# A change to a kernel

A Trainium2 kernel in Tile. Each change is traced through the code before it is run; then its result is given, and at the end why.

## The inputs

From the reference program:

~~~python
D_MODEL = 2048
BATCH = 1
SEQ = 256
DEPTH = 1
D_MIX = D_MODEL
D_LRU = D_MIX // 2
D_RET = D_MIX - D_LRU
LRU_BLOCKS = 8
LRU_BLOCK_W = D_LRU // LRU_BLOCKS
CONV_W = 4
LRU_C = 8.0
RET_HEADS = 8
RET_HD = D_RET // RET_HEADS
CHUNK = 128
ROPE_BASE = 10000.0
D_FF = ((8 * D_MODEL + 3 * 256 - 1) // (3 * 256)) * 256
EPS = 1e-6
SPLITS = (D_LRU, 2 * D_LRU, 2 * D_LRU + D_RET, 2 * D_LRU + 2 * D_RET, 2 * D_LRU + 3 * D_RET)
D_IN = 2 * D_LRU + 4 * D_RET
kernel_name = "hymba_rglru_retention_hybrid"
_drawn_inputs = setup_inputs
def setup_inputs(seed: int = 0) -> dict:
    key = jax.random.key(seed)
    ks = jax.random.split(key, 20)
    f32 = jnp.float32
    def nrm(k, shape, scale):
        return jax.random.normal(k, shape, f32) * scale
    u = jax.random.uniform(ks[8], (DEPTH, D_LRU), f32, 0.9, 0.999)
    s = u ** (1.0 / LRU_C)
    lru_lambda = jnp.log(s) - jnp.log1p(-s)
    return {
        "x": nrm(ks[0], (BATCH, SEQ, D_MODEL), 1.0),
        "ln1_w": 1.0 + nrm(ks[1], (DEPTH, D_MODEL), 0.02),
        "w_in": nrm(ks[2], (DEPTH, D_MODEL, D_IN), D_MODEL ** -0.5),
        "conv_w": nrm(ks[3], (DEPTH, CONV_W, D_LRU), CONV_W ** -0.5),
        "conv_b": nrm(ks[4], (DEPTH, D_LRU), 0.01),
        "gate_a_w": nrm(ks[5], (DEPTH, LRU_BLOCKS, LRU_BLOCK_W, LRU_BLOCK_W), LRU_BLOCK_W ** -0.5),
        "gate_a_b": nrm(ks[6], (DEPTH, D_LRU), 0.01),
        "gate_x_w": nrm(ks[7], (DEPTH, LRU_BLOCKS, LRU_BLOCK_W, LRU_BLOCK_W), LRU_BLOCK_W ** -0.5),
        "gate_x_b": nrm(ks[9], (DEPTH, D_LRU), 0.01),
        "lru_lambda": lru_lambda,
        "ret_gn_w": 1.0 + nrm(ks[10], (DEPTH, D_RET), 0.02),
        "w_out": nrm(ks[11], (DEPTH, D_MIX, D_MODEL), D_MIX ** -0.5),
        "ln2_w": 1.0 + nrm(ks[12], (DEPTH, D_MODEL), 0.02),
        "w_ffn_gate": nrm(ks[13], (DEPTH, D_MODEL, D_FF), D_MODEL ** -0.5),
        "w_ffn_up": nrm(ks[14], (DEPTH, D_MODEL, D_FF), D_MODEL ** -0.5),
        "w_ffn_down": nrm(ks[15], (DEPTH, D_FF, D_MODEL), D_FF ** -0.5),
        "final_norm_w": 1.0 + nrm(ks[16], (D_MODEL,), 0.02),
    }
def setup_inputs(seed=0):
    import zlib
    import numpy as np
    out = dict(_drawn_inputs(seed))
    spreads = {}
    factors = {'ln1_w': 2.929,
     'conv_b': 9.048,
     'gate_a_b': 64.0,
     'gate_x_b': 64.0,
     'ret_gn_w': 6.952,
     'ln2_w': 4.275,
     'final_norm_w': 8.456}
    for name, (base, spread) in spreads.items():
        noise = np.random.default_rng([zlib.crc32(name.encode()), seed]).standard_normal(out[name].shape)
        drawn = base * np.exp(spread * noise) if base else spread * noise
        out[name] = __import__('jax').numpy.asarray(drawn.astype(out[name].dtype))
    for name, factor in factors.items():
        out[name] = (out[name] * factor).astype(out[name].dtype)
    return out
~~~

## The kernel

This version passes the check below.

~~~python
import math
from contextlib import ExitStack
import concourse.bass as bass
import concourse.tile as tile
from concourse import mybir
from concourse._compat import with_exitstack
F32 = mybir.dt.float32
F32R = mybir.dt.float32r
AF = mybir.ActivationFunctionType
ALU = mybir.AluOpType
PSUM = bass.MemoryType.PSUM
P = 128
D = 2048
S = 256
KT = D // P
DFF = 5632
FT = DFF // P
NLRU = 8
NH = 8
EPS = 1e-6
TINY = 1e-30
C_LN1, C_LN2, C_CW, C_CB, C_BA, C_BX, C_LAM, C_GN = 0, 16, 32, 64, 72, 80, 88, 96
N_SMALL = 104
SUMMED = 2
@with_exitstack
def tile_hymba_layer(ctx: ExitStack, tc: tile.TileContext, A: dict, out: bass.AP):
    nc = tc.nc
    v, act, pool, pe = nc.vector, nc.scalar, nc.gpsimd, nc.tensor
    cpool = ctx.enter_context(tc.tile_pool(name="consts", bufs=1))
    apool = ctx.enter_context(tc.tile_pool(name="acts", bufs=58))
    xpool = ctx.enter_context(tc.tile_pool(name="resid", bufs=10))
    rpool = ctx.enter_context(tc.tile_pool(name="raw", bufs=5))
    wpool = ctx.enter_context(tc.tile_pool(name="split", bufs=4))
    tpool = ctx.enter_context(tc.tile_pool(name="tmp", bufs=8))
    epool = ctx.enter_context(tc.tile_pool(name="conv", bufs=2))
    pmm = ctx.enter_context(tc.tile_pool(name="pmm", bufs=4, space=PSUM))
    paux = ctx.enter_context(tc.tile_pool(name="paux", bufs=4, space=PSUM))
    counter = [0]
    def nm(s):
        counter[0] += 1
        return f"{s}_{counter[0]}"
    def act_tile(name, dt=F32):
        return apool.tile([P, 512], dt, tag="act", name=nm(name))
    def tmp(name):
        return tpool.tile([P, S], F32, tag="tmp", name=nm(name))
    def bank(name):
        return pmm.tile([P, 512], F32, tag="mm", name=nm(name))
    def aux(name):
        return paux.tile([P, 512], F32, tag="aux", name=nm(name))
    xt = []
    for i in range(KT // 2):
        xt.append(xpool.tile([P, 512], F32, tag="xh", name=f"x_{i}"))
    small = cpool.tile([P, N_SMALL], F32, name="small")
    def xs(k):
        return xt[k // 2][:, (k % 2) * S : (k % 2) * S + S]
    ident = cpool.tile([P, P], F32, name="ident")
    ones = cpool.tile([P, P], F32, name="ones")
    eps_t = cpool.tile([P, 1], F32, name="eps_t")
    v.memset(ones, 1.0)
    v.memset(eps_t, EPS)
    warm = cpool.tile([P, 1], F32, name="warm")
    act.activation(out=warm, in_=eps_t, func=AF.Tanh)
    ps_warm = aux("warm")
    for _ in range(9):
        pe.matmul(ps_warm[:, :P], ones, ones, start=True, stop=True)
    def col(c):
        return small[:, c : c + 1]
    def split(dst_h, dst_l, src):
        act.copy(out=dst_h, in_=src)
        v.tensor_tensor(out=dst_l, in0=src, in1=dst_h.bitcast(F32), op=ALU.subtract)
    class Unit:
        def __init__(self, src, pieces=1, before=None, after=None):
            self.src, self.pieces, self.before, self.after = src, pieces, before, after
            self.h, self.l = [], []
        def load(self, j):
            raw = rpool.tile([P, 1024], F32, tag="raw", name=nm("raw"))
            h = wpool.tile([P, 1024], F32R, tag="wh", name=nm("wh"))
            l = wpool.tile([P, 1024], F32R, tag="wl", name=nm("wl"))
            n = 1024 // self.pieces
            for p in range(self.pieces):
                o = p * n
                nc.sync.dma_start(out=raw[:, o : o + n], in_=self.src[:, j * 1024 + o : j * 1024 + o + n])
                if self.before:
                    self.before(j * self.pieces + p)
            for p in range(self.pieces):
                o = p * n
                split(h[:, o : o + n], l[:, o : o + n], raw[:, o : o + n])
                if self.after:
                    self.after(j * self.pieces + p)
            self.h.append(h)
            self.l.append(l)
        def part(self, k, w, c0, cw):
            o = k * w + c0
            j, o = o // 1024, o % 1024
            return self.h[j][:, o : o + cw], self.l[j][:, o : o + cw]
    halfway = []
    program = []
    def mm_fm(ps, wh, wl, hl, first, last):
        pe.matmul(ps, wh, hl, start=first, stop=False)
        pe.matmul(ps[:, :S], wl, hl[:, :S], start=False, stop=last)
    def mm_fm1(ps, wh, wl, hl, first, last):
        pe.matmul(ps, wh, hl[:, :S], start=first, stop=False)
        pe.matmul(ps, wh, hl[:, S:], start=False, stop=False)
        pe.matmul(ps, wl, hl[:, :S], start=False, stop=last)
    def mm_tm(ps, hl, t, wh, wl, first, last):
        if isinstance(hl, tuple):
            h, l, o = hl
            ah, al = h[:, o + t * P : o + t * P + P], l[:, o + t * P : o + t * P + P]
        else:
            ah, al = hl[:, t * P : t * P + P], hl[:, S + t * P : S + t * P + P]
        pe.matmul(ps, ah, wh, start=first, stop=False)
        pe.matmul(ps, ah, wl, start=False, stop=False)
        pe.matmul(ps, al, wh, start=False, stop=last)
    def halves(ps, dst):
        act.copy(out=dst, in_=ps[:, S : 2 * S])
        v.tensor_tensor(out=dst, in0=ps[:, :S], in1=dst, op=ALU.add)
    def fm_tile(unit, acts, order, post, one=False, room=bank):
        def run():
            ps = room("fm")
            for n, k in enumerate(order):
                if n == 8 and halfway:
                    halfway.pop()()
                wh, wl = unit.part(k, P, 0, P)
                if one:
                    mm_fm1(ps[:, :S], wh, wl, acts[k], n == 0, n == len(order) - 1)
                else:
                    mm_fm(ps, wh, wl, acts[k], n == 0, n == len(order) - 1)
            post(ps)
        program.append(([unit], run))
    def tm_block(units, acts, post, together=1, split=()):
        pieces = [(0, 0, 512)] + [(1, c0, cw) for c0, cw in split or [(0, 512)]]
        ps = {}
        def mm(unit, i, k, piece):
            t, c0, cw = piece
            wh, wl = unit.part(k, 512, c0, cw)
            first, last = i == 0 and k == 0, i == len(units) - 1 and k == 3
            mm_tm(ps[piece][:, c0 : c0 + cw], acts(4 * i + k), t, wh, wl, first, last)
        def chunk(first, group):
            def run():
                if first == 0:
                    for piece in pieces:
                        ps[piece] = bank("tm")
                its = [(unit, first + n, k) for n, unit in enumerate(group) for k in range(4)]
                if first + len(group) < len(units):
                    for it in its:
                        for piece in pieces:
                            mm(*it, piece)
                    return
                for piece in pieces:
                    for it in its:
                        mm(*it, piece)
                    t, c0, cw = piece
                    post(t, ps[piece], c0, cw)
            return run
        n = len(units) - together
        for i in range(n):
            program.append(([units[i]], chunk(i, [units[i]])))
        program.append((units[n:], chunk(n, units[n:])))
    later = []
    def defer(steps, f):
        later.append([steps, f])
    def tick():
        due = []
        for e in later:
            e[0] -= 1
        due = [e for e in later if e[0] <= 0]
        for e in due:
            later.remove(e)
        for e in due:
            e[1]()
    def rsqrt_small(dst, var, scale, n):
        t0 = cpool.tile([P, n], F32, name=nm("rs0"))
        t1 = cpool.tile([P, n], F32, name=nm("rs1"))
        act.activation(out=t1, in_=var, func=AF.Sqrt, scale=scale, bias=eps_t)
        v.tensor_scalar(out=t0, in0=var, scalar1=scale, scalar2=EPS, op0=ALU.mult, op1=ALU.add)
        v.reciprocal(out=t1, in_=t1)
        v.tensor_tensor(out=t0, in0=t0, in1=t1, op=ALU.mult)
        v.tensor_tensor(out=t0, in0=t0, in1=t1, op=ALU.mult)
        v.tensor_scalar(out=t0, in0=t0, scalar1=-0.5, scalar2=1.5, op0=ALU.mult, op1=ALU.add)
        v.tensor_tensor(out=dst, in0=t0, in1=t1, op=ALU.mult)
    def rms_scale(sumsq, r_tok, r_bc, then=None):
        ps = aux("rms")
        for t in range(2):
            pe.matmul(ps[:, 2 * t : 2 * t + 2], sumsq[:, t * P : t * P + P], ones[:, 0:2], start=True, stop=True)
        rsqrt_small(r_tok, ps[:, 0:4:2], 1.0 / D, 2)
        dg = tmp("diag")
        for t in range(2):
            v.tensor_scalar(
                out=dg[:, t * P : t * P + P], in0=ident, scalar1=r_tok[:, t : t + 1], scalar2=None, op0=ALU.mult
            )
        def spread():
            ps2 = aux("rmsb")
            pe.matmul(ps2[:, :S], ones, dg, start=True, stop=True)
            act.copy(out=r_bc, in_=ps2[:, :S])
            if then:
                then()
        halfway.append(spread)
    r1_tok = cpool.tile([P, 2], F32, name="r1_tok")
    r1 = cpool.tile([P, S], F32, name="r1")
    r2_tok = cpool.tile([P, 2], F32, name="r2_tok")
    sumsq = cpool.tile([P, 512], F32, name="sumsq")
    u = [None] * KT
    def make_u(k):
        hl = act_tile("u", F32R)
        act.activation(out=hl[:, :S], in_=xs(k), func=AF.Copy, scale=col(C_LN1 + k))
        v.scalar_tensor_tensor(
            out=hl[:, S:], in0=xs(k), scalar=col(C_LN1 + k), in1=hl[:, :S].bitcast(F32),
            op0=ALU.mult, op1=ALU.subtract,
        )
        u[k] = hl
        if k == 1:
            act.activation(out=sumsq, in_=xt[0], func=AF.Square)
        elif k % 2:
            sq = act_tile("sq")
            act.activation(out=sq, in_=xt[k // 2], func=AF.Square)
            pool.tensor_tensor(out=sumsq, in0=sumsq, in1=sq, op=ALU.add)
        if k == KT - 1:
            pool.tensor_tensor(out=sumsq[:, :S], in0=sumsq[:, :S], in1=sumsq[:, S:], op=ALU.add)
    gw = [None] * 4
    c2 = cpool.tile([P, NLRU], F32, name="c2")
    xcs = [None] * NLRU
    xc = [None] * 4
    tt = [None] * 4
    iu = [None] * 4
    hs = [None] * 4
    def pair(lst, n, name):
        if lst[n // 2] is None:
            lst[n // 2] = act_tile(name)
        return lst[n // 2][:, (n % 2) * S : (n % 2) * S + S]
    def load_gates():
        for i in range(4):
            raw = act_tile("gw")
            nc.sync.dma_start(out=raw, in_=A["gates"][i])
            gw[i] = (act_tile("gh", F32R), act_tile("gl", F32R))
            split(gw[i][0], gw[i][1], raw)
    def lru_decay():
        lam = small[:, C_LAM : C_LAM + NLRU]
        n8 = [P, NLRU]
        al, e, q, s, p = (cpool.tile(n8, F32, name=nm("lam")) for _ in range(5))
        v.scalar_tensor_tensor(out=al, in0=lam, scalar=-1.0, in1=lam, op0=ALU.mult, op1=ALU.max)
        act.activation(out=e, in_=al, func=AF.Tanh, scale=1.0 / 16.0)
        v.tensor_scalar(out=q, in0=e, scalar1=1.0, scalar2=None, op0=ALU.add)
        v.reciprocal(out=q, in_=q)
        v.scalar_tensor_tensor(out=e, in0=e, scalar=1.0, in1=q, op0=ALU.subtract, op1=ALU.mult)
        for _ in range(3):
            v.tensor_tensor(out=e, in0=e, in1=e, op=ALU.mult)
        v.tensor_scalar(out=q, in0=e, scalar1=2.0, scalar2=None, op0=ALU.add)
        v.reciprocal(out=q, in_=q)
        v.tensor_tensor(out=q, in0=q, in1=e, op=ALU.mult)
        v.tensor_tensor(out=s, in0=q, in1=q, op=ALU.mult)
        v.tensor_scalar(out=p, in0=s, scalar1=1.0 / 19.0, scalar2=None, op0=ALU.mult)
        for m in range(8, 0, -1):
            v.scalar_tensor_tensor(out=p, in0=p, scalar=1.0 / (2 * m + 1), in1=s, op0=ALU.add, op1=ALU.mult)
        v.scalar_tensor_tensor(out=p, in0=p, scalar=1.0, in1=q, op0=ALU.add, op1=ALU.mult)
        v.tensor_scalar(out=al, in0=lam, scalar1=-1.0, scalar2=0.0, op0=ALU.mult, op1=ALU.max)
        v.scalar_tensor_tensor(out=p, in0=p, scalar=2.0, in1=al, op0=ALU.mult, op1=ALU.add)
        v.tensor_scalar(out=c2, in0=p, scalar1=4.0, scalar2=None, op0=ALU.mult)
    def lru_in(n, ps):
        xe = epool.tile([P, 260], F32, tag="xe", name=nm("xe"))
        pool.memset(xe[:, 0:3], 0.0)
        v.tensor_tensor(out=xe[:, 3 : 3 + S], in0=ps[:, :S], in1=r1, op=ALU.mult)
        c = pair(xc, n, "xc")
        act.activation(out=c, in_=xe[:, 0:S], func=AF.Identity, scale=col(C_CW + n), bias=col(C_CB + n))
        for tap in range(1, 4):
            v.scalar_tensor_tensor(
                out=c, in0=xe[:, tap : tap + S], scalar=col(C_CW + 8 * tap + n), in1=c, op0=ALU.mult, op1=ALU.add
            )
        xcs[n] = act_tile("xcs", F32R)
        split(xcs[n][:, :S], xcs[n][:, S:], c)
    def lru_gate(n):
        c = pair(xc, n, "xc")
        ps = aux("gate")
        for g in range(2):
            wh, wl = (w[:, (n % 2) * 256 + g * P : (n % 2) * 256 + g * P + P] for w in gw[n // 2])
            mm_fm1(ps[:, g * S : g * S + S], wh, wl, xcs[n], True, True)
        r, i = tmp("r"), tmp("i")
        act.activation(out=r, in_=ps[:, :S], func=AF.Sigmoid, bias=col(C_BA + n))
        act.activation(out=i, in_=ps[:, S:], func=AF.Sigmoid, bias=col(C_BX + n))
        t = pair(tt, n, "tt")
        act.activation(out=t, in_=r, func=AF.Tanh, scale=c2[:, n : n + 1])
        v.tensor_scalar(out=t, in0=t, scalar1=TINY, scalar2=None, op0=ALU.max)
        pool.tensor_tensor(out=pair(iu, n, "iu"), in0=i, in1=c, op=ALU.mult)
    root = [None] * 4
    def lru_roots():
        for i in range(4):
            root[i] = act_tile("root")
            act.activation(out=root[i], in_=tt[i], func=AF.Sqrt)
    def lru_scan(n):
        t, s = pair(tt, n, "tt"), pair(root, n, "root")
        p, a, b = tmp("p"), tmp("a"), tmp("b")
        v.scalar_tensor_tensor(out=p, in0=t, scalar=1.0, in1=s, op0=ALU.add, op1=ALU.mult)
        v.reciprocal(out=p, in_=p)
        v.scalar_tensor_tensor(out=a, in0=t, scalar=1.0, in1=s, op0=ALU.subtract, op1=ALU.mult)
        v.scalar_tensor_tensor(out=a, in0=a, scalar=-1.0, in1=p, op0=ALU.mult, op1=ALU.mult)
        act.activation(out=b, in_=s, func=AF.Square)
        v.tensor_tensor(out=b, in0=b, in1=t, op=ALU.add)
        v.tensor_tensor(out=b, in0=b, in1=p, op=ALU.mult)
        v.tensor_tensor(out=b, in0=b, in1=pair(iu, n, "iu"), op=ALU.mult)
        v.tensor_tensor_scan(out=pair(hs, n, "hs"), data0=a, data1=b, initial=0.0, op0=ALU.mult, op1=ALU.add)
    y = [None] * KT
    def lru_out(n, ps):
        g, q = tmp("g"), tmp("q")
        v.tensor_tensor(out=g, in0=ps[:, :S], in1=r1, op=ALU.mult)
        act.activation(out=q, in_=g, func=AF.Square, scale=math.sqrt(0.044715))
        v.scalar_tensor_tensor(out=q, in0=q, scalar=1.0, in1=g, op0=ALU.add, op1=ALU.mult)
        act.activation(out=q, in_=q, func=AF.Tanh, scale=math.sqrt(2.0 / math.pi))
        v.scalar_tensor_tensor(out=g, in0=q, scalar=1.0, in1=g, op0=ALU.add, op1=ALU.mult)
        v.scalar_tensor_tensor(out=g, in0=g, scalar=0.5, in1=pair(hs, n, "hs"), op0=ALU.mult, op1=ALU.mult)
        hl = act_tile("y", F32R)
        split(hl[:, :S], hl[:, S:], g)
        y[n] = hl
    trig = [None]
    cr = cpool.tile([P, S], F32, name="cr")
    sr = cpool.tile([P, S], F32, name="sr")
    decay = [None] * NH
    qk = {}
    vv = [None] * 4
    sg = [None] * 4
    oo = [None] * 4
    def load_ret():
        for h in range(NH):
            decay[h] = act_tile("decay")
            pool.dma_start(out=decay[h][:, :384], in_=A["decay"][h])
    def rope_tables():
        pool.tensor_tensor(out=cr, in0=trig[0][:, :S], in1=r1, op=ALU.mult)
        pool.tensor_tensor(out=sr, in0=trig[0][:, S:], in1=r1, op=ALU.mult)
    half = {}
    def qk_half(which, j, e, ps):
        t = tmp("qk")
        halves(ps, t)
        half[(which, j, e)] = t
        if e == 1:
            a, b = half.pop((which, j, 0)), t
            o = act_tile("rope")
            m, n = tmp("m"), tmp("n")
            pool.tensor_tensor(out=m, in0=b, in1=sr, op=ALU.mult)
            pool.tensor_tensor(out=n, in0=a, in1=sr, op=ALU.mult)
            v.tensor_tensor(out=a, in0=a, in1=cr, op=ALU.mult)
            v.tensor_tensor(out=b, in0=b, in1=cr, op=ALU.mult)
            for g in range(2):
                rows, cs = slice(64 * g, 64 * g + 64), slice(S * g, S * g + S)
                v.tensor_tensor(out=o[0:64, cs], in0=a[rows, :], in1=m[rows, :], op=ALU.subtract)
                v.tensor_tensor(out=o[64:128, cs], in0=b[rows, :], in1=n[rows, :], op=ALU.add)
            qk[(which, j)] = o
    def v_out(c, t, ps):
        vv[2 * t + c] = act_tile("v")
        act.activation(out=vv[2 * t + c], in_=ps, func=AF.Copy, scale=r1_tok[:, t : t + 1])
    def rg_out(c, t, ps):
        g, s = act_tile("rg"), act_tile("sg")
        act.activation(out=g, in_=ps, func=AF.Copy, scale=r1_tok[:, t : t + 1])
        act.activation(out=s, in_=g, func=AF.Tanh, scale=0.5)
        v.scalar_tensor_tensor(out=s, in0=s, scalar=1.0, in1=g, op0=ALU.add, op1=ALU.mult)
        sg[2 * t + c] = s
    def head(h):
        cs = slice(S * (h % 2), S * (h % 2) + S)
        q, k = qk[("q", h // 2)][:, cs], qk[("k", h // 2)][:, cs]
        ps = aux("sc")
        pe.matmul(ps[:, 0:S], k[:, 0:P], q, start=True, stop=True)
        pe.matmul(ps[:, S : S + P], k[:, P:S], q[:, P:S], start=True, stop=True)
        sc = act_tile("sc")
        v.tensor_tensor(out=sc[:, :384], in0=ps[:, :384], in1=decay[h][:, :384], op=ALU.mult)
        def pv():
            c, o = h // 4, (h % 4) * P
            po = aux("pv")
            v0, v1 = vv[c][:, o : o + P], vv[2 + c][:, o : o + P]
            pe.matmul(po[:, 0:P], sc[:, 0:P], v0, start=True, stop=True)
            pe.matmul(po[:, P : 2 * P], sc[:, P : 2 * P], v0, start=True, stop=False)
            pe.matmul(po[:, P : 2 * P], sc[:, 2 * P : 3 * P], v1, start=False, stop=True)
            for t in range(2):
                if oo[2 * t + c] is None:
                    oo[2 * t + c] = act_tile("o")
                act.copy(out=oo[2 * t + c][:, o : o + P], in_=po[:, t * P : t * P + P])
        defer(1, pv)
    mv = cpool.tile([P, 16, 2], F32, name="mv")
    gr = cpool.tile([P, 16], F32, name="gr")
    gnh = cpool.tile([P, NH], F32, name="gnh")
    def group_norm():
        for t in range(2):
            for h in range(NH):
                o = oo[2 * t + h // 4][:, (h % 4) * P : (h % 4) * P + P]
                st = epool.tile([P, 6], F32, tag="st", name=nm("st"))
                v.bn_stats(out=st, in_=o)
                v.bn_aggr(out=mv[:, 8 * t + h, :], in_=st)
        rsqrt_small(gr, mv[:, :, 1], 1.0, 16)
        v.tensor_scalar(out=gnh, in0=small[:, C_GN : C_GN + NH], scalar1=0.5, scalar2=None, op0=ALU.mult)
    def group_norm_apply(i):
        t, c = i % 2, i // 2
        for h in range(4 * c, 4 * c + 4):
            o = oo[2 * t + c][:, (h % 4) * P : (h % 4) * P + P]
            n = 8 * t + h
            pool.tensor_scalar(
                out=o, in0=o, scalar1=mv[:, n, 0:1], scalar2=gr[:, n : n + 1], op0=ALU.subtract, op1=ALU.mult
            )
        o = oo[2 * t + c]
        pool.tensor_tensor(out=o, in0=o, in1=sg[2 * t + c], op=ALU.mult)
    def ret_y(h):
        ps = aux("yt")
        for t in range(2):
            o = oo[2 * t + h // 4][:, (h % 4) * P : (h % 4) * P + P]
            pe.transpose(ps[:, t * P : t * P + P], o, ident)
        hl = act_tile("y", F32R)
        g = gnh[:, h : h + 1]
        act.activation(out=hl[:, :S], in_=ps[:, :S], func=AF.Copy, scale=g)
        v.scalar_tensor_tensor(
            out=hl[:, S:], in0=ps[:, :S], scalar=g, in1=hl[:, :S].bitcast(F32), op0=ALU.mult, op1=ALU.subtract
        )
        y[NLRU + h] = hl
    hh = [None] * (KT // 2)
    hf = [None]
    class Left:
        names = ("a11", "a21", "a12", "a22", "s1", "s2", "s3", "s4")
        def __init__(self, f, sums):
            self.h, self.l = [act_tile("ah", F32R)], [act_tile("al", F32R)]
            split(self.h[0], self.l[0], f)
            if sums:
                a11, a21, a12, a22 = (f[:, n * P : n * P + P] for n in range(4))
                g = act_tile("s")
                s1, s2, s3, s4 = (g[:, n * P : n * P + P] for n in range(4))
                v.tensor_tensor(out=s1, in0=a22, in1=a21, op=ALU.subtract)
                v.tensor_tensor(out=s2, in0=a11, in1=s1, op=ALU.add)
                v.tensor_tensor(out=s3, in0=a11, in1=a21, op=ALU.subtract)
                v.tensor_tensor(out=s4, in0=a12, in1=s2, op=ALU.subtract)
                self.h.append(act_tile("sh", F32R))
                self.l.append(act_tile("sl", F32R))
                split(self.h[1], self.l[1], g)
        def __getitem__(self, which):
            n = self.names.index(which)
            o = n % 4 * P
            return self.h[n // 4][:, o : o + P], self.l[n // 4][:, o : o + P]
    def out_post(f, ps):
        x = xs(f)
        if f < KT - 2:
            t = act_tile("op")[:, :S]
            halves(ps, t)
            v.tensor_tensor(out=x, in0=x, in1=t, op=ALU.add)
        else:
            v.tensor_tensor(out=x, in0=ps[:, :S], in1=x, op=ALU.add)
        if f % 2 == 0:
            hf[0] = act_tile("hf")
        act.activation(out=hf[0][:, (f % 2) * S : (f % 2) * S + S], in_=x, func=AF.Copy, scale=col(C_LN2 + f))
        if f % 2:
            hh[f // 2] = Left(hf[0], f // 2 < SUMMED)
        sq = sumsq[:, :S] if f == 0 else act_tile("sq")[:, :S]
        act.activation(out=sq, in_=x, func=AF.Square)
        if f:
            v.tensor_tensor(out=sumsq[:, :S], in0=sumsq[:, :S], in1=sq, op=ALU.add)
    r2_half = cpool.tile([P, 2], F32, name="r2_half")
    r2_sq = cpool.tile([P, 2], F32, name="r2_sq")
    def norm2():
        ps = bank("rms")
        for t in range(2):
            pe.matmul(ps[:, 2 * t : 2 * t + 2], sumsq[:, t * P : t * P + P], ones[:, 0:2], start=True, stop=True)
        rsqrt_small(r2_tok, ps[:, 0:4:2], 1.0 / D, 2)
        v.tensor_scalar(out=r2_half, in0=r2_tok, scalar1=0.5, scalar2=None, op0=ALU.mult)
        v.tensor_tensor(out=r2_sq, in0=r2_half, in1=r2_tok, op=ALU.mult)
    htok = {}
    def resid_tok(cb):
        for t in range(2):
            ps = bank("ht")
            for i in range(4):
                pe.transpose(ps[:, i * P : i * P + P], xs(4 * cb + i)[:, t * P : t * P + P], ident)
            htok[(cb, t)] = xpool.tile([P, 512], F32, tag="xh", name=nm("htok"))
            act.copy(out=htok[(cb, t)], in_=ps)
    NB = DFF // 512
    ff = [None] * (FT // 2)
    ffh = [None] * (FT // 2)
    ffl = [None] * (FT // 2)
    class Quad:
        def __init__(self, j, i):
            self.src, self.sums = A["w_gu"][j * (KT // 2) + i], i < SUMMED
            self.parts = {}
        def cut(self, names, raw):
            h, l = (wpool.tile([P, 1024], F32R, tag=g, name=nm(g)) for g in ("wh", "wl"))
            split(h, l, raw)
            for n, name in enumerate(names):
                self.parts[name] = h[:, n * 512 : n * 512 + 512], l[:, n * 512 : n * 512 + 512]
        def load(self, half):
            r = rpool.tile([P, 1024], F32, tag="raw", name=nm("raw"))
            nc.sync.dma_start(out=r, in_=self.src[:, half * 1024 : half * 1024 + 1024])
            if not self.sums:
                self.cut(("b22", "b21") if half else ("b11", "b12"), r)
                return
            if half == 0:
                self.ra = r
                self.parts["b11"] = act_tile("bh", F32R), act_tile("bl", F32R)
                split(*self.parts["b11"], r[:, :512])
                return
            b11, b12, b22, b21 = self.ra[:, :512], self.ra[:, 512:], r[:, :512], r[:, 512:]
            ta, tb = (rpool.tile([P, 1024], F32, tag="raw", name=nm("sum")) for _ in range(2))
            t1, t2, t3, t4 = ta[:, :512], ta[:, 512:], tb[:, :512], tb[:, 512:]
            v.tensor_tensor(out=t1, in0=b11, in1=b12, op=ALU.add)
            v.tensor_tensor(out=t2, in0=t1, in1=b22, op=ALU.add)
            self.cut(("t1", "t2"), ta)
            v.tensor_tensor(out=t3, in0=b12, in1=b22, op=ALU.add)
            v.tensor_tensor(out=t4, in0=t2, in1=b21, op=ALU.add)
            self.cut(("t3", "t4"), tb)
            self.cut(("b22", "b21"), r)
    EIGHT = (
        ("c11", "a11", "b11"), ("c11", "a12", "b21"), ("c21", "a21", "b11"), ("c21", "a22", "b21"),
        ("c12", "a11", "b12"), ("c12", "a12", "b22"), ("c22", "a21", "b12"), ("c22", "a22", "b22"),
    )
    SEVEN = (
        ("p1", "a11", "b11"), ("p5", "s1", "t1"), ("p6", "s2", "t2"), ("p7", "s3", "t3"),
        ("c11", "a12", "b21"), ("c21", "a22", "t4"), ("c12", "s4", "b22"),
    )
    def ffn_block(j):
        quads = [Quad(j, i) for i in range(KT // 2)]
        todo = [(i, p) for i, q in enumerate(quads) for p in (SEVEN if q.sums else EIGHT)]
        firsts, lasts = {}, {}
        for n, (i, (c, _, _)) in enumerate(todo):
            firsts.setdefault(c, n)
            lasts[c] = n
        ps, at = {}, [0]
        post = ffn_post(j, ps)
        def step(i):
            def run():
                while at[0] < len(todo) and todo[at[0]][0] == i:
                    n, (c, a, b) = at[0], todo[at[0]][1]
                    if firsts[c] == n:
                        ps[c] = (bank if c[0] == "p" else aux)(c)
                    (ah, al), (bh, bl) = hh[i][a], quads[i].parts[b]
                    pe.matmul(ps[c], ah, bh, start=firsts[c] == n, stop=False)
                    pe.matmul(ps[c], ah, bl, start=False, stop=False)
                    pe.matmul(ps[c], al, bh, start=False, stop=lasts[c] == n)
                    if lasts[c] == n:
                        post(c)
                    at[0] += 1
                if j == 0 and i == SUMMED:
                    norm2()
                if j == 0 and i > 3:
                    resid_tok(i - 4)
            return run
        for i, q in enumerate(quads):
            program.append(([q], step(i)))
    def ffn_post(j, ps):
        part = {}
        def other(c, name, a, b, op=ALU.subtract):
            part[c] = act_tile(name)
            v.tensor_tensor(out=part[c], in0=a, in1=b, op=op)
        def gated(t):
            g, u, th = part["c21" if t else "c11"], part["c22" if t else "c12"], act_tile("th")
            act.activation(out=th, in_=g, func=AF.Tanh, scale=r2_half[:, t : t + 1])
            v.scalar_tensor_tensor(out=g, in0=th, scalar=1.0, in1=g, op0=ALU.add, op1=ALU.mult)
            v.scalar_tensor_tensor(out=g, in0=u, scalar=r2_sq[:, t : t + 1], in1=g, op0=ALU.mult, op1=ALU.mult)
        def turn(b):
            pt = bank("ft")
            for c in range(2):
                for t, g in enumerate((part["c11"], part["c21"])):
                    o = c * S + t * P
                    pe.transpose(pt[:, o : o + P], g[:, (2 * b + c) * P : (2 * b + c) * P + P], ident)
            ff[2 * j + b] = act_tile("ff")
            act.copy(out=ff[2 * j + b], in_=pt)
        def post(c):
            if c == "p1":
                part["c11"] = act_tile("c11")
                act.copy(out=part["c11"], in_=ps[c])
            elif c == "p7":
                n = act_tile("n")
                v.tensor_tensor(out=n, in0=ps["p6"], in1=part["c11"], op=ALU.subtract)
                other("c12", "c12", n, ps["p5"])
                other("c21", "c21", n, ps["p7"])
                other("c22", "c22", part["c21"], ps["p5"])
            elif c in ("c11", "c12", "c22"):
                v.tensor_tensor(out=part[c], in0=ps[c], in1=part[c], op=ALU.add)
            elif c == "c21":
                v.tensor_tensor(out=part[c], in0=ps[c], in1=part[c], op=ALU.subtract)
            if c == "c12":
                gated(0)
            if c == "c22":
                gated(1)
                defer(3, lambda: turn(0))
                defer(4, lambda: turn(1))
        return post
    def ff_split(p):
        ffh[p], ffl[p] = act_tile("ffh", F32R), act_tile("ffl", F32R)
        split(ffh[p], ffl[p], ff[p])
    fw = [None] * 4
    def load_fw():
        for c in range(4):
            fw[c] = act_tile("fw")
            nc.sync.dma_start(out=fw[c], in_=A["final_norm_w"][c * 512 : c * 512 + 512].partition_broadcast(P))
    ssq = cpool.tile([P, 2, 5], F32, name="ssq")
    pre = cpool.tile([P, 2], F32, name="pre")
    m3 = cpool.tile([P, 2], F32, name="m3")
    r3 = cpool.tile([P, 2], F32, name="r3")
    def down_post(cb, t, ps, c0, cw):
        h = htok[(cb, t)][:, c0 : c0 + cw]
        n = cb + (c0 > 0)
        v.tensor_tensor(out=h, in0=ps[:, c0 : c0 + cw], in1=h, op=ALU.add)
        j = act_tile("junk")
        act.activation(out=j[:, :cw], in_=h, func=AF.Square, accum_out=ssq[:, t, n : n + 1])
        if c0 + cw < 512 or cb < 3:
            pool.tensor_tensor(out=h, in0=h, in1=fw[cb][:, c0 : c0 + cw], op=ALU.mult)
            if (cb, t) == (2, 0):
                act.activation(out=warm, in_=ssq[:, t, n : n + 1], func=AF.Sqrt)
            if n == 2 + t:
                p = pre[:, t : t + 1]
                v.tensor_reduce(out=p, in_=ssq[:, t, : n + 1], axis=mybir.AxisListType.X, op=ALU.add)
                v.tensor_scalar(out=p, in0=p, scalar1=1.0 / D, scalar2=EPS, op0=ALU.mult, op1=ALU.add)
            return
        q, r, w = ssq[:, t, n : n + 1], r3[:, t : t + 1], m3[:, t : t + 1]
        act.activation(out=r, in_=q, func=AF.Sqrt, scale=1.0 / D, bias=pre[:, t : t + 1])
        v.tensor_scalar(out=w, in0=q, scalar1=1.0 / D, scalar2=pre[:, t : t + 1], op0=ALU.mult, op1=ALU.add)
        v.reciprocal(out=r, in_=r)
        v.tensor_scalar(out=w, in0=w, scalar1=-0.5, scalar2=r, op0=ALU.mult, op1=ALU.mult)
        v.tensor_scalar(out=w, in0=w, scalar1=r, scalar2=1.5, op0=ALU.mult, op1=ALU.add)
        v.tensor_scalar(out=r, in0=w, scalar1=r, scalar2=None, op0=ALU.mult)
        rows = out[t * P : t * P + P, :]
        for c in (0, 1, 3, 2):
            z = htok[(c, t)]
            if c == 3:
                v.scalar_tensor_tensor(
                    out=h, in0=h, scalar=r, in1=fw[cb][:, c0 : c0 + cw], op0=ALU.mult, op1=ALU.mult
                )
                if c0:
                    v.tensor_scalar(out=z[:, :c0], in0=z[:, :c0], scalar1=r, scalar2=None, op0=ALU.mult)
            elif c == 2 and t == 0:
                pool.tensor_scalar(out=z, in0=z, scalar1=r, scalar2=None, op0=ALU.mult)
            elif c == 1:
                act.activation(out=z, in_=z, func=AF.Copy, scale=r)
            else:
                v.tensor_scalar(out=z, in0=z, scalar1=r, scalar2=None, op0=ALU.mult)
            (act if c % 2 and t else nc.sync).dma_start(out=rows[:, c * 512 : c * 512 + 512], in_=z)
    def load_x(k):
        if k == 0:
            nc.sync.dma_start(out=small, in_=A["small"])
        if k < 2:
            nc.sync.dma_start(out=xt[0][:, k * S : k * S + S], in_=A["x"][0][:, k * S : k * S + S])
        elif k % 2 == 0:
            nc.sync.dma_start(out=xt[k // 2], in_=A["x"][k // 2])
    g0 = [
        Unit(A["w_lx0"][i], 2, lambda k, i=i: load_x(4 * i + k), lambda k, i=i: make_u(4 * i + k)) for i in range(4)
    ]
    g0_ps = []
    def group0(i):
        def run():
            if i == 0:
                for _ in range(4):
                    g0_ps.append(bank("g0"))
            for k in range(4):
                a = u[4 * i + k]
                for p in range(3):
                    for f in range(4):
                        wh, wl = g0[i].part(k, 512, f * P, P)
                        pe.matmul(
                            g0_ps[f][:, :S], (wh, wh, wl)[p], a[:, S:] if p == 1 else a[:, :S],
                            start=i == 0 and k == 0 and p == 0, stop=i == 3 and k == 3 and p == 2,
                        )
                if i == 3 and k == 2:
                    rms_scale(sumsq[:, :S], r1_tok, r1, then)
            if i == 1:
                nc.sync.dma_start(out=ident, in_=A["ident"])
            if i == 3:
                load_gates()
                trig[0] = act_tile("trig")
                nc.sync.dma_start(out=trig[0], in_=A["trig"])
        def then():
            for n in range(4):
                lru_in(n, g0_ps[n])
                defer(5 + n, lambda n=n: lru_gate(n))
            lru_decay()
        return run
    for i in range(4):
        program.append(([g0[i]], group0(i)))
    for n in range(4, NLRU):
        def post(ps, n=n):
            defer(1, lambda: lru_in(n, ps))
            defer(9, lambda: lru_gate(n))
            if n == NLRU - 1:
                defer(10, lru_roots)
                for m in range(NLRU):
                    defer((12, 15, 18, 20, 22, 24, 26, 28)[m], lambda m=m: lru_scan(m))
        fm_tile(Unit(A["w_lx1"][n - 4]), u, range(KT), post, one=True, room=aux if n < 6 else bank)
    first = [True]
    for which in ("k", "q"):
        for j in range(4):
            for e in range(2):
                def post(ps, which=which, j=j, e=e):
                    if first[0]:
                        rope_tables()
                        first[0] = False
                    if (which, j, e) == ("q", 1, 0):
                        load_ret()
                    qk_half(which, j, e, ps)
                fm_tile(Unit(A["w_" + which][2 * j + e]), u, range(KT), post)
    for c in range(2):
        tm_block([Unit(A["w_v"][4 * c + i]) for i in range(4)], lambda k: u[k], lambda t, ps, c0, cw, c=c: v_out(c, t, ps))
    for c in range(2):
        def post(t, ps, c0, cw, c=c):
            rg_out(c, t, ps)
            if t == 1 and c == 1:
                defer(2, group_norm)
                for i in range(4):
                    defer(2, lambda i=i: group_norm_apply(i))
                for h in range(NH):
                    defer(7 + h // 4, lambda h=h: ret_y(h))
        tm_block([Unit(A["w_rg"][4 * c + i]) for i in range(4)], lambda k: u[k], post)
    head_at = len(program) - 8
    for n in range(NLRU):
        fm_tile(Unit(A["w_lg"][n]), u, range(KT), lambda ps, n=n: lru_out(n, ps), one=True)
    order = list(range(6)) + list(range(NLRU, KT)) + [6, 7]
    for f in range(KT):
        fm_tile(Unit(A["w_out"][f]), y, order, lambda ps, f=f: out_post(f, ps), one=f >= KT - 2)
    for j in range(NB):
        ffn_block(j)
    for cb in range(4):
        if cb == 0:
            program.append(([], load_fw))
        units = [
            Unit(A["w_down"][11 * cb + i], 1, (lambda k, i=i: ff_split(2 * i + k)) if cb == 0 else None)
            for i in range(11)
        ]
        tm_block(
            units, lambda k: (ffh[k // 2], ffl[k // 2], (k % 2) * S),
            lambda t, ps, c0, cw, cb=cb: down_post(cb, t, ps, c0, cw),
            together=2 if cb == 3 else 1, split=[(0, 256), (256, 256)] if cb == 3 else (),
        )
    AHEAD = 3
    loads = [(un, j) for units, _ in program for un in units for j in range(2)]
    done, need = 0, 0
    for step, (units, run) in enumerate(program):
        need += 2 * len(units)
        while done < min(len(loads), need + AHEAD):
            un, j = loads[done]
            un.load(j)
            done += 1
        if head_at <= step < head_at + NH:
            head(step - head_at)
        run()
        tick()
    while later:
        tick()
def _fm(w, np):
    k, n = w.shape
    return w.reshape(k // P, P, n // P, P).transpose(2, 1, 0, 3).reshape(n // P, P, k)
def _tm(w, np):
    k, n = w.shape
    a = w.reshape(k // 512, 4, P, n // 512, 512).transpose(3, 0, 2, 1, 4)
    return a.reshape(n // 512 * (k // 512), P, 2048)
def _quads(left, right, np):
    k, n = left.shape
    a, b = (w.reshape(k // 256, 2, P, n // 512, 512).transpose(3, 0, 1, 2, 4) for w in (left, right))
    q = np.stack([a[:, :, 0], b[:, :, 0], b[:, :, 1], a[:, :, 1]], axis=3)
    return q.reshape(n // 512 * (k // 256), P, 2048)
def _rope_order(np):
    idx = []
    for j in range(NH // 2):
        for e in range(2):
            for h in (2 * j, 2 * j + 1):
                idx.extend(range(h * P + 64 * e, h * P + 64 * e + 64))
    return np.array(idx)
def kernel(**inputs):
    import numpy as np
    import concourse.bacc as bacc
    from concourse.bass_utils import run_bass_kernel_spmd
    f32 = np.float32
    g = {k: np.asarray(a) for k, a in inputs.items()}
    w_in = g["w_in"][0]
    seg = [w_in[:, i * 1024 : i * 1024 + 1024] for i in range(6)]
    rope = _rope_order(np)
    def cols(a):
        return a.reshape(-1, P).T
    arrays = {
        "x": g["x"][0].T.reshape(KT // 2, 2, P, S).transpose(0, 2, 1, 3).reshape(KT // 2, P, 512),
        "small": np.concatenate(
            [
                cols(g["ln1_w"][0]), cols(g["ln2_w"][0]), cols(g["conv_w"][0].reshape(-1)), cols(g["conv_b"][0]),
                cols(g["gate_a_b"][0]), cols(g["gate_x_b"][0]), cols(g["lru_lambda"][0]), cols(g["ret_gn_w"][0]),
            ],
            axis=1,
        ),
        "gates": np.stack([g["gate_a_w"][0], g["gate_x_w"][0]], axis=1)
        .reshape(4, 2, 2, P, P).transpose(0, 3, 1, 2, 4).reshape(4, P, 512),
        "w_lx0": _tm(seg[0][:, :512], np),
        "w_lx1": _fm(seg[0][:, 512:], np),
        "w_lg": _fm(seg[1], np),
        "w_q": _fm(seg[2][:, rope], np),
        "w_k": _fm(seg[3][:, rope], np),
        "w_v": _tm(seg[4], np),
        "w_rg": _tm(seg[5], np),
        "w_out": _fm(g["w_out"][0], np),
        "w_gu": _quads(g["w_ffn_gate"][0], g["w_ffn_up"][0], np),
        "w_down": _tm(g["w_ffn_down"][0], np),
        "final_norm_w": g["final_norm_w"],
    }
    pos = np.arange(S, dtype=f32)
    inv = (f32(10000.0) ** (-np.arange(0, P, 2, dtype=f32) / f32(P))).astype(f32)
    ang = (pos[:, None] * inv[None, :]).astype(f32)
    trig = np.concatenate([np.cos(ang).T, np.sin(ang).T], axis=1).astype(f32)
    arrays["trig"] = np.concatenate([trig, trig], axis=0)
    lg = np.log1p(-np.exp2(-5.0 - np.arange(NH, dtype=np.float64)))
    i, j = np.arange(S)[None, :], np.arange(P)[:, None]
    dec = np.where(i >= j, np.exp(lg[:, None, None] * np.maximum(i - j, 0)), 0.0) * P**-0.5
    arrays["decay"] = np.concatenate([dec, dec[:, :, :P]], axis=2).astype(f32)
    arrays["ident"] = np.eye(P, dtype=f32)
    nc = bacc.Bacc("TRN2", target_bir_lowering=False, num_devices=1)
    feed, aps = {}, {}
    for name, a in arrays.items():
        a = np.ascontiguousarray(a)
        feed[f"in_{name}"] = a
        aps[name] = nc.dram_tensor(f"in_{name}", a.shape, mybir.dt.from_np(a.dtype), kind="ExternalInput").ap()
    out = nc.dram_tensor("out", (S, D), F32, kind="ExternalOutput").ap()
    with tile.TileContext(nc, schedule_with_timeline_sim=True) as tc:
        tile_hymba_layer(tc, aps, out)
    r = run_bass_kernel_spmd(nc, [feed], core_ids=[0])
    return r.results[0]["out"].reshape(1, S, D)
~~~

## The check

Each version is built for the chip and then run in the instruction-level simulator with its race detector on. The run must end, and the outputs must be finite and agree with the reference within bounds. A version can fail by a data race, a semaphore race, a deadlock, NaN or inf, wrong values, a read of memory that it has not written, or a refusal by the build. The simulator fills memory that was never written with NaN and refuses most reads of bytes that still belong to an earlier tile. Tile gives a tile its slot at its first write; tiles of one tag take their slots in the order in which the code first writes them, while other ready work may be reordered; a deadlock over slots is found when the kernel is built.

## Change 1, to the kernel above

~~~diff
--- before.py
+++ after.py
@@ -22,6 +22,7 @@
 C_LN1, C_LN2, C_CW, C_CB, C_BA, C_BX, C_LAM, C_GN = 0, 16, 32, 64, 72, 80, 88, 96
 N_SMALL = 104
 SUMMED = 2
+SUMMED_DOWN = 5
 @with_exitstack
 def tile_hymba_layer(ctx: ExitStack, tc: tile.TileContext, A: dict, out: bass.AP):
     nc = tc.nc
@@ -31,8 +32,10 @@
     xpool = ctx.enter_context(tc.tile_pool(name="resid", bufs=10))
     rpool = ctx.enter_context(tc.tile_pool(name="raw", bufs=5))
     wpool = ctx.enter_context(tc.tile_pool(name="split", bufs=4))
-    tpool = ctx.enter_context(tc.tile_pool(name="tmp", bufs=8))
-    epool = ctx.enter_context(tc.tile_pool(name="conv", bufs=2))
+    early = ctx.enter_context(ExitStack())
+    epool = early.enter_context(tc.tile_pool(name="conv", bufs=2))
+    tpool = early.enter_context(tc.tile_pool(name="tmp", bufs=8))
+    late = []
     pmm = ctx.enter_context(tc.tile_pool(name="pmm", bufs=4, space=PSUM))
     paux = ctx.enter_context(tc.tile_pool(name="paux", bufs=4, space=PSUM))
     counter = [0]
@@ -41,6 +44,8 @@
         return f"{s}_{counter[0]}"
     def act_tile(name, dt=F32):
         return apool.tile([P, 512], dt, tag="act", name=nm(name))
+    def late_tile(name, dt=F32):
+        return late[0].tile([P, 512], dt, tag="late", name=nm(name))
     def tmp(name):
         return tpool.tile([P, S], F32, tag="tmp", name=nm(name))
     def bank(name):
@@ -463,11 +468,9 @@
             act.copy(out=htok[(cb, t)], in_=ps)
     NB = DFF // 512
     ff = [None] * (FT // 2)
-    ffh = [None] * (FT // 2)
-    ffl = [None] * (FT // 2)
     class Quad:
-        def __init__(self, j, i):
-            self.src, self.sums = A["w_gu"][j * (KT // 2) + i], i < SUMMED
+        def __init__(self, src, sums, before=None):
+            self.src, self.sums, self.before = src, sums, before
             self.parts = {}
         def cut(self, names, raw):
             h, l = (wpool.tile([P, 1024], F32R, tag=g, name=nm(g)) for g in ("wh", "wl"))
@@ -477,6 +480,8 @@
         def load(self, half):
             r = rpool.tile([P, 1024], F32, tag="raw", name=nm("raw"))
             nc.sync.dma_start(out=r, in_=self.src[:, half * 1024 : half * 1024 + 1024])
+            if half == 0 and self.before:
+                self.before()
             if not self.sums:
                 self.cut(("b22", "b21") if half else ("b11", "b12"), r)
                 return
@@ -503,35 +508,47 @@
         ("p1", "a11", "b11"), ("p5", "s1", "t1"), ("p6", "s2", "t2"), ("p7", "s3", "t3"),
         ("c11", "a12", "b21"), ("c21", "a22", "t4"), ("c12", "s4", "b22"),
     )
-    def ffn_block(j):
-        quads = [Quad(j, i) for i in range(KT // 2)]
-        todo = [(i, p) for i, q in enumerate(quads) for p in (SEVEN if q.sums else EIGHT)]
+    def block(quads, lefts, post, ps, tail=(), after=None):
+        n = len(quads) - (2 if tail else 0)
+        todo = [(i, c, a, b, 0, 512) for i, q in enumerate(quads[:n]) for c, a, b in (SEVEN if q.sums else EIGHT)]
+        for c, c0, cw in tail:
+            todo += [(n, c, a, b, c0, cw, i) for i in range(n, len(quads)) for o, a, b in EIGHT if o == c[:3]]
         firsts, lasts = {}, {}
-        for n, (i, (c, _, _)) in enumerate(todo):
-            firsts.setdefault(c, n)
-            lasts[c] = n
-        ps, at = {}, [0]
-        post = ffn_post(j, ps)
+        for m, (_, c, *_) in enumerate(todo):
+            firsts.setdefault(c, m)
+            lasts[c] = m
+        at = [0]
         def step(i):
             def run():
                 while at[0] < len(todo) and todo[at[0]][0] == i:
-                    n, (c, a, b) = at[0], todo[at[0]][1]
-                    if firsts[c] == n:
-                        ps[c] = (bank if c[0] == "p" else aux)(c)
-                    (ah, al), (bh, bl) = hh[i][a], quads[i].parts[b]
-                    pe.matmul(ps[c], ah, bh, start=firsts[c] == n, stop=False)
-                    pe.matmul(ps[c], ah, bl, start=False, stop=False)
-                    pe.matmul(ps[c], al, bh, start=False, stop=lasts[c] == n)
-                    if lasts[c] == n:
+                    m, (_, c, a, b, c0, cw, *q) = at[0], todo[at[0]]
+                    if firsts[c] == m:
+                        ps[c] = (aux if c in ("c11", "c12", "c21", "c22") else bank)(c)
+                    q = q[0] if q else i
+                    (ah, al), (bh, bl) = lefts[q][a], (t[:, c0 : c0 + cw] for t in quads[q].parts[b])
+                    p, last = ps[c][:, c0 : c0 + cw], lasts[c] == m
+                    pe.matmul(p, ah, bh, start=firsts[c] == m, stop=False)
+                    pe.matmul(p, ah, bl, start=False, stop=False)
+                    pe.matmul(p, al, bh, start=False, stop=last)
+                    if last:
                         post(c)
                     at[0] += 1
-                if j == 0 and i == SUMMED:
-                    norm2()
-                if j == 0 and i > 3:
-                    resid_tok(i - 4)
+                if after:
+                    after(i)
             return run
-        for i, q in enumerate(quads):
-            program.append(([q], step(i)))
+        for i in range(n):
+            program.append(([quads[i]], step(i)))
+        if tail:
+            program.append((quads[n:], step(n)))
+    def ffn_block(j):
+        def after(i):
+            if j == 0 and i == SUMMED:
+                norm2()
+            if j == 0 and i > 3:
+                resid_tok(i - 4)
+        ps = {}
+        quads = [Quad(A["w_gu"][j * (KT // 2) + i], i < SUMMED) for i in range(KT // 2)]
+        block(quads, hh, ffn_post(j, ps), ps, after=after)
     def ffn_post(j, ps):
         part = {}
         def other(c, name, a, b, op=ALU.subtract):
@@ -568,25 +585,70 @@
                 gated(0)
             if c == "c22":
                 gated(1)
-                defer(3, lambda: turn(0))
-                defer(4, lambda: turn(1))
+                wait = SUMMED_DOWN if j == NB - 1 else SUMMED
+                defer(wait + 1, lambda: turn(0))
+                defer(wait + 2, lambda: turn(1))
         return post
-    def ff_split(p):
-        ffh[p], ffl[p] = act_tile("ffh", F32R), act_tile("ffl", F32R)
-        split(ffh[p], ffl[p], ff[p])
     fw = [None] * 4
     def load_fw():
         for c in range(4):
-            fw[c] = act_tile("fw")
+            fw[c] = late_tile("fw")
             nc.sync.dma_start(out=fw[c], in_=A["final_norm_w"][c * 512 : c * 512 + 512].partition_broadcast(P))
     ssq = cpool.tile([P, 2, 5], F32, name="ssq")
     pre = cpool.tile([P, 2], F32, name="pre")
     m3 = cpool.tile([P, 2], F32, name="m3")
     r3 = cpool.tile([P, 2], F32, name="r3")
-    def down_post(cb, t, ps, c0, cw):
+    dl = [None] * (FT // 2)
+    def down_block(d):
+        ps = {}
+        def make(p):
+            dl[p] = Left(ff[p], p < SUMMED_DOWN)
+        def tile_of(c):
+            return 2 * d + int(c[2]) - 1, int(c[1]) - 1
+        def into(c, a, b=None, op=ALU.add):
+            h = htok[tile_of(c)]
+            t = a
+            if b is not None:
+                t = act_tile("part")
+                v.tensor_tensor(out=t, in0=a, in1=b, op=ALU.subtract)
+            v.tensor_tensor(out=h, in0=h, in1=t, op=op)
+            return t
+        def post(c):
+            if c == "p1":
+                ps["a1"] = act_tile("part")
+                act.copy(out=ps["a1"], in_=ps[c])
+                into("c11", ps["a1"])
+            elif c == "p7":
+                n = act_tile("n")
+                v.tensor_tensor(out=n, in0=ps["p6"], in1=ps["a1"], op=ALU.subtract)
+                into("c12", n, ps["p5"])
+                m = into("c21", n, ps["p7"], ALU.subtract)
+                into("c22", m, ps["p5"])
+            elif c[0] == "c":
+                cb, t = tile_of(c)
+                if d and c == "c22":
+                    h = htok[cb, t]
+                    v.tensor_tensor(out=h[:, :S], in0=ps[c][:, :S], in1=h[:, :S], op=ALU.add)
+                    down_post(cb, t, 0, S)
+                    v.tensor_tensor(out=h[:, S:], in0=ps[c][:, S:], in1=h[:, S:], op=ALU.add)
+                elif c == "c22b":
+                    h = htok[cb, t][:, S:]
+                    v.tensor_tensor(out=h, in0=ps[c][:, S:], in1=h, op=ALU.add)
+                    down_post(cb, t, S, S)
+                else:
+                    h = htok[cb, t]
+                    v.tensor_tensor(out=h, in0=ps[c], in1=h, op=ALU.add)
+                    down_post(cb, t, 0, 512)
+        n = FT // 2
+        quads = [
+            Quad(A["w_down"][d * n + i], i < SUMMED_DOWN, (lambda i=i: make(i)) if d == 0 else None) for i in range(n)
+        ]
+        tail = [("c11", 0, 512), ("c12", 0, 512), ("c21", 0, 512)]
+        tail += [("c22", 0, S), ("c22b", S, S)] if d else [("c22", 0, 512)]
+        block(quads, dl, post, ps, tail)
+    def down_post(cb, t, c0, cw):
         h = htok[(cb, t)][:, c0 : c0 + cw]
         n = cb + (c0 > 0)
-        v.tensor_tensor(out=h, in0=ps[:, c0 : c0 + cw], in1=h, op=ALU.add)
         j = act_tile("junk")
         act.activation(out=j[:, :cw], in_=h, func=AF.Square, accum_out=ssq[:, t, n : n + 1])
         if c0 + cw < 512 or cb < 3:
@@ -701,20 +763,16 @@
     order = list(range(6)) + list(range(NLRU, KT)) + [6, 7]
     for f in range(KT):
         fm_tile(Unit(A["w_out"][f]), y, order, lambda ps, f=f: out_post(f, ps), one=f >= KT - 2)
+    def swap():
+        early.close()
+        late.append(ctx.enter_context(tc.tile_pool(name="late", bufs=5)))
+    program.append(([], swap))
     for j in range(NB):
         ffn_block(j)
-    for cb in range(4):
-        if cb == 0:
+        if j == 5:
             program.append(([], load_fw))
-        units = [
-            Unit(A["w_down"][11 * cb + i], 1, (lambda k, i=i: ff_split(2 * i + k)) if cb == 0 else None)
-            for i in range(11)
-        ]
-        tm_block(
-            units, lambda k: (ffh[k // 2], ffl[k // 2], (k % 2) * S),
-            lambda t, ps, c0, cw, cb=cb: down_post(cb, t, ps, c0, cw),
-            together=2 if cb == 3 else 1, split=[(0, 256), (256, 256)] if cb == 3 else (),
-        )
+    for d in range(2):
+        down_block(d)
     AHEAD = 3
     loads = [(un, j) for units, _ in program for un in units for j in range(2)]
     done, need = 0, 0
@@ -737,6 +795,10 @@
     k, n = w.shape
     a = w.reshape(k // 512, 4, P, n // 512, 512).transpose(3, 0, 2, 1, 4)
     return a.reshape(n // 512 * (k // 512), P, 2048)
+def _sides(w):
+    k, n = w.shape
+    a = w.reshape(k, n // 1024, 2, 512)
+    return (a[:, :, e].reshape(k, n // 2) for e in range(2))
 def _quads(left, right, np):
     k, n = left.shape
     a, b = (w.reshape(k // 256, 2, P, n // 512, 512).transpose(3, 0, 1, 2, 4) for w in (left, right))
@@ -780,7 +842,7 @@
         "w_rg": _tm(seg[5], np),
         "w_out": _fm(g["w_out"][0], np),
         "w_gu": _quads(g["w_ffn_gate"][0], g["w_ffn_up"][0], np),
-        "w_down": _tm(g["w_ffn_down"][0], np),
+        "w_down": _quads(*_sides(g["w_ffn_down"][0]), np),
         "final_norm_w": g["final_norm_w"],
     }
     pos = np.arange(S, dtype=f32)
~~~

### Trace

1. Hunks in order.
 - `SUMMED_DOWN = 5` is a new constant.
 - `conv` and `tmp` move onto an inner ExitStack `early`, and the list `late` appears.
 - `late_tile` is added, tag "late", [P,512].
 - `ffh`/`ffl` go. `Quad` takes `src, sums, before`, and `before` runs at half 0.
 - `ffn_block` is generalised to `block`, with column ranges and a tail over two quads.
 - The turn delays become `wait + 1`, `wait + 2`.
 - `fw` moves to the late pool.
 - `down_block` replaces the down `tm_block`, and `down_post` loses its PSUM add.
 - `swap` is placed after the `w_out` steps, `load_fw` after FFN block 5.
 - On the host, `w_down` is packed by `_quads(*_sides(...))`.

2. Space. Per partition, acts take 58·2048 = 118784, resid 20480, raw 20480, split 2·4·4096 = 32768 and consts about 7.6 KB. `early` takes 8·1024 for tmp, 2·1056 for xe and 2·32 for st, 10368 bytes in all. The total is about 210460 against about 212,800 usable. `late` takes 5·2048 = 10240, below the 10368 it replaces, so the peak is the old one.

3. Does anything use `tmp` or `epool` after `swap`? `tmp(` appears in rms_scale, lru_gate, lru_scan, lru_out and qk_half, `epool` in lru_in and group_norm. The last deferred scan is 28 ticks after the last lx1 step, and 16 qk, 16 v/rg, 8 lg and 16 out steps follow it. Of the SBUF pools norm2 uses only `cpool`. The conv and tmp pools are the last SBUF pools opened, so closing them keeps stack order in SBUF. The later exit of `early` by `ctx` finds it empty.

4. `load_fw` needs `late[0]`. It runs after block 5, and `swap` ran before block 0. Four fw tiles fit five slots. Their DMA lands on bytes of closed pools, whose users all precede it in the code, and Tile supplies the waits.

5. Host layout. `_sides` gives each side 1024 columns: side 0 holds column blocks 0 and 2, side 1 holds 1 and 3. `_quads` then yields 2·22 = 44 rows, indexed `d * n + i` with n = 22. The stack order a0,b0,b1,a1 is b11,b12,b22,b21, matching `cut`. Column block 2d is left, and `tile_of` returns `2 * d + int(c[2]) - 1`; "c12" gives cb 2d+1, t 0. Consistent.

6. Left operand. `turn` writes ff at `c * S + t * P`, so its columns run (k0,t0),(k0,t1),(k1,t0),(k1,t1), exactly a11,a21,a12,a22 of `Left.names`. ff[2j+b] holds channels 256(2j+b) onward, the rows of quad 2j+b.

7. Algebra against ffn_post. There n = p6−p1, c12 = ps+(n−p5), c21 = ps−(n−p7), c22 = ps+((n−p7)−p5). In down_block, `into("c12", n, ps["p5"])` adds n−p5. `m = into("c21", n, ps["p7"], ALU.subtract)` subtracts n−p7 from h and returns it. `into("c22", m, ps["p5"])` adds m−p5. c11 gets p1. All agree, and each DVE instruction has at most one PSUM tensor.

8. Tail of d=1. c22 accumulates 512 columns over quads 5..19, then columns 0..255 over 20 and 21. "c22b" takes a fresh `bank`, starts on columns 256..511 and covers quads 20, 21. The post of c22 adds both halves of ps, c22b adds the remainder. Is anything counted twice or lost? The filter `o == c[:3]` gives two products per quad to each, so every product appears once. The right half of c22 never gets a stop flag; by the Trainium skill's PSUM page, last_mm has no observable effect on hardware. Reads touch only written columns.

9. ssq. For t=0, c11 is cb 2, n=2, so pre sums 0..2; c12 is cb 3 with c0=0, cw=512, and finishes with slot 3. For t=1, c21 writes slot 2, c22 writes slot 3 and forms pre from 0..3, c22b writes slot 4 and finishes. All four htok of a row are ready at each finish, and the fw product follows every add on those columns.

10. Banks. Down d=0 holds p1,p5,p6,p7 in all four pmm banks during steps 0..4. The turns of block 10 are deferred 6 and 7: ticks after FFN step 7 and down steps 0..4 make six, so turn(0) is coded after step 4, where p7's post has released them. c11,c12,c21,c22 fill the four aux banks, freed by the DVE adds. ff[20] is written long before make(20), coded before step 18.

11. Act slots, 58. FFN block 10 step 1: hh 20, ff 19, block 9's two parts, block 10's parts and n 5, bh/bl 4, about 50. At make(21): dl 0..20 is 42+10 = 52, plus ff[21], ah, al = 55. All dl stay, 54, for d=1. Before the d=0 tail step, need+3 loads d=1 quad 0 both halves and quad 1 half 0: bh,bl twice = 4, total 58, full. Then `j = act_tile("junk")` of the tail is number 59.

12. Is that a cycle? A slot frees when quad 0's bh/bl finish, after the three p1 matmuls of d=1 step 0. Those need bh/bl (coded before junk), dl[0] and a pmm bank, idle since the turns. PE's tail matmuls before them need no act tile, and their wh tiles are loaded. The aux banks free through `v.tensor_tensor(out=h, in0=ps[c], in1=h...)`, before junk. So p1 runs, frees two slots, and the junks follow one another. Quad 2's bh/bl come after the junks in tag order, and step 0 does not need them. Step 0 then frees four dl[0] tiles. No cycle.

13. Five summed quads in a row: wh gets three tiles per quad, slots four. Quad k+1's t3/t4 cut waits for step k's matmuls, which use quad k's tiles. Raw needs ra,r,ta,tb plus the next ra = 5. The step 4 posts need act tiles coded after make(6), which depends on ff[6] alone. That holds too.

14. Names: `block` reads `lefts[q][a]` at run time, when `dl[i]` is made two steps ahead. `post` has its own local n. The starred unpackings are valid.

15. Weighing: no fault found. The riskiest access is the junk tile with all 58 act slots taken, closed by the p1 matmuls that read `self.parts["b11"]` and free it. The remaining doubt is the scheduler's handling of that full tag and the swapped pools. The forecast is a pass.

Verdict before the run: it passes the check (chance of passing: 80 in 100).

### Result

The version deadlocked.

~~~text
DeadlockException: Deadlock detected!
Tile ft_1304_6593 (needed by I-6594, InstMatmult from kernel.py::567) is waiting for a slot of tag 'mm' of pool 'pmm' (bufs=4); all of that tag's slots are held by p1_1297_6565, p5_1298_6569, p6_1299_6573, p7_1300_6577.
Tile c11_1380_6935 (needed by I-6936, InstMatmult from kernel.py::530) is waiting for a slot of tag 'aux' of pool 'paux' (bufs=4); all of that tag's slots are held by c11_1301_6581, c12_1303_6589, c21_1302_6585, c22_1325_6680.
Tile wh_1369_6905 (needed by I-6907, InstTensorCopy from kernel.py::74) is waiting for a slot of tag 'wh' of pool 'split' (bufs=4); all of that tag's slots are held by wh_1353_6837, wh_1355_6843, wh_1357_6847, wh_1367_6899.
Tile raw_1383_6947 (needed by I-6948, InstDMACopy from kernel.py::482) is waiting for a slot of tag 'raw' of pool 'raw' (bufs=5); all of that tag's slots are held by raw_1347_6801, raw_1359_6851, raw_1364_6893, raw_1373_6913, sum_1366_6896.
If the tiles on a line above must be live at the same time, raise bufs= for their tag or give some of them another tag.
  line 865, in kernel: with tile.TileContext(nc, schedule_with_timeline_sim=True) as tc:
~~~

## Trying a fix

The `ft` tile waits for one of four mm slots, all held by `p1_1297` to `p7_1300`. `ft_1304` directly follows `c12_1303`, so `turn(0)` is coded after step 0 of an FFN block. Its delay of 3 should end after step 1: FFN step 7, step 0, step 1. The new entry `program.append(([], load_fw))` after block 5 adds a tick, so it ends after step 0 of block 6. There `ff` is coded before the act tile `c11` of p1's post in step 1. Tag order makes that tile, and all reads of the p banks, wait for `ff`, which needs `ft`. From `ft_1304`, the code's names count exactly to `c22_1325` in step 2. The repair must load `fw` without an extra program entry; the hook of block 5's last step keeps its place. The other new entry, `swap`, has no pending delay to shift, and block 10's count of six is right.

~~~diff
--- before.py
+++ after.py
@@ -547,4 +547,6 @@
             if j == 0 and i > 3:
                 resid_tok(i - 4)
+            if j == 5 and i == KT // 2 - 1:
+                load_fw()
         ps = {}
         quads = [Quad(A["w_gu"][j * (KT // 2) + i], i < SUMMED) for i in range(KT // 2)]
@@ -770,6 +772,4 @@
     for j in range(NB):
         ffn_block(j)
-        if j == 5:
-            program.append(([], load_fw))
     for d in range(2):
         down_block(d)
~~~

Block 5's turns fall after steps 1 and 2 of block 6, as in the other blocks, when the p banks have been read. `load_fw` still follows `swap`, and four tiles fit five late slots. No tile is added. The down blocks have not been scheduled yet: the full act tag at the first tail and the c22 bank read after a half-width stop remain the risks. The recount finds no cycle there, so a pass is likelier. Chance of passing: 79 in 100.

The patched version passed the check.

The build now orders all of the program and the outputs agree, so the added tick is confirmed and the down blocks show no second fault in this check. The version was not run on a chip. The patch cures the fault and gives up no part of the change; `load_fw` in `swap` looks like another place. The try's "must" is too strict: with the entry kept, delays one tick longer for block 5's turns would also place them after steps 1 and 2. The forecast's "as in the other blocks" is too wide: block 10's turns follow down steps 4 and 5.

## Why change 1 failed

The deciding rule is the check's: tiles of one tag are first written in code order, free slots or not. Every program entry, even one with no units, ends in `tick()`, so an entry can move a deferred turn ahead of a post of the same tag. Before the change no entry stood between FFN blocks, so each turn(0) there followed step 1's posts. The empty entry stood before the down projection, whose `tm_block` held only two of the four mm banks at that point.

On a chip. The build stops while the instructions are being ordered, so no program exists and nothing reaches a chip.

The trace in hindsight. Step 4 is where the fault was passed over. It checked load_fw's pool, slots and bytes, and never asked what `program.append(([], load_fw))` does to `later`. Step 10 counted ticks only for block 10, which has the longer delay, and that count of six is right. The other blocks were left uncounted.

The loop `for step, (units, run) in enumerate(program)` ends in `run()` and `tick()`, also for an empty `units`. A count by hand over block 5's last step, the empty entry and block 6's first step would have placed turn(0) before `post("p7")`, with four p tiles in a pool of `bufs=4`.

Steps 11 and 12 looked for a cycle where the 58 act slots fill up, and the patched version shows that none closes there. The act tag's first-write order binds even with slots free, and that was not tested at an FFN turn. Step 3 checked pool lifetimes around `swap` but not its added tick; no turn is pending there. Step 15's "no fault found" missed this.

To carry over. When a change inserts or moves an entry in a list whose every entry advances a deferral counter, recount each pending deferral across it, and look at each deferred tile request that then comes before the posts that release its full tag. It deadlocks when those posts wait for it in turn, as here through the first-write order of the `act` tag.
